# A change to a kernel

A Trainium2 kernel in raw Bass. Each change is traced through the code before it is run; then its result is given, and at the end why.

## The inputs

From the reference program:

~~~python
D_MODEL = 1024
BATCH = 1
SEQ = 1024
DEPTH = 1
DEC_BATCH = 8
DEC_SEQ = 1
PAST_LEN = 8192
PAGE_SIZE = 128
EPS = 1e-6
POOL_GROUPS = 4
POOL_IN = D_MODEL // 2
POOL_GC = POOL_IN // POOL_GROUPS
POOL_OUT_GC = D_MODEL // POOL_GROUPS
POOL_WINDOWS = (2, 4, 8, 16)
POOL_HIST = max(POOL_WINDOWS) - 1
RET_HEADS = 4
RET_DK = D_MODEL // 8
RET_DV = D_MODEL // RET_HEADS
RET_CHUNK = 128
ROPE_BASE = 10000.0
N_GROUPS = 4
EXPERTS_PER_GROUP = 8
N_EXPERTS = N_GROUPS * EXPERTS_PER_GROUP
TOP_K_EXPERT = 2
D_EXPERT = D_MODEL // 4
MOE_BLOCK = 128
QK_W = RET_HEADS * RET_DK
V_W = RET_HEADS * RET_DV
IN_SPLITS = (POOL_IN, POOL_IN + QK_W, POOL_IN + 2 * QK_W, POOL_IN + 2 * QK_W + V_W, POOL_IN + 2 * QK_W + V_W + D_MODEL)
IN_WIDTH = POOL_IN + 2 * QK_W + V_W + 2 * D_MODEL
kernel_name = 'hybrid_pool_retention_hmoe_step'
_drawn_inputs = setup_inputs
def setup_inputs(seed: int = 0) -> dict:
    key = jax.random.key(seed)
    ks = jax.random.split(key, 18)
    def nrm(k, shape, scale):
        return jax.random.normal(k, shape, jnp.float32) * scale
    return {
        'x_prompt': nrm(ks[0], (BATCH, SEQ, D_MODEL), 1.0),
        'x_sample': nrm(ks[1], (DEC_BATCH, DEC_SEQ, D_MODEL), 1.0),
        'state_pool': nrm(ks[2], (DEPTH, DEC_BATCH, POOL_HIST, POOL_IN), 1.0),
        'state_ret': nrm(ks[3], (DEPTH, DEC_BATCH, RET_HEADS, RET_DK, RET_DV), 0.5),
        'g_mix': 1.0 + nrm(ks[4], (DEPTH, D_MODEL), 0.05),
        'w_in': nrm(ks[5], (DEPTH, D_MODEL, IN_WIDTH), D_MODEL ** -0.5),
        'w_pool': nrm(ks[6], (DEPTH, POOL_GROUPS, POOL_GC, POOL_OUT_GC), POOL_GC ** -0.5),
        'pool_scale': 1.0 + nrm(ks[7], (DEPTH, D_MODEL), 0.1),
        'ret_gn': 1.0 + nrm(ks[8], (DEPTH, D_MODEL), 0.05),
        'w_out': nrm(ks[9], (DEPTH, D_MODEL, D_MODEL), D_MODEL ** -0.5),
        'g_ffn': 1.0 + nrm(ks[10], (DEPTH, D_MODEL), 0.05),
        'w_grp': nrm(ks[11], (DEPTH, D_MODEL, N_GROUPS), D_MODEL ** -0.5),
        'w_exp': nrm(ks[12], (DEPTH, D_MODEL, N_GROUPS, EXPERTS_PER_GROUP), D_MODEL ** -0.5),
        'w1': nrm(ks[13], (DEPTH, N_EXPERTS, D_MODEL, D_EXPERT), D_MODEL ** -0.5),
        'w3': nrm(ks[14], (DEPTH, N_EXPERTS, D_MODEL, D_EXPERT), D_MODEL ** -0.5),
        'w2': nrm(ks[15], (DEPTH, N_EXPERTS, D_EXPERT, D_MODEL), D_EXPERT ** -0.5),
        'g_final': 1.0 + nrm(ks[16], (D_MODEL,), 0.05),
    }
def setup_inputs(seed=0):
    import zlib
    import numpy as np
    out = dict(_drawn_inputs(seed))
    spreads = {}
    factors = {}
    for name, (base, spread) in spreads.items():
        noise = np.random.default_rng([zlib.crc32(name.encode()), seed]).standard_normal(out[name].shape)
        drawn = base * np.exp(spread * noise) if base else spread * noise
        out[name] = __import__('jax').numpy.asarray(drawn.astype(out[name].dtype))
    for name, factor in factors.items():
        out[name] = (out[name] * factor).astype(out[name].dtype)
    return out
~~~

## The kernel

This version passes the check below. Parts that the changes do not touch are left out, as marked.

~~~python
from contextlib import ExitStack
import numpy as np
import concourse.bass as bass
from concourse import mybir
F32 = mybir.dt.float32
F32R = mybir.dt.float32r
BF16 = mybir.dt.bfloat16
I32 = mybir.dt.int32
ALU = mybir.AluOpType
ACT = mybir.ActivationFunctionType
AX = mybir.AxisListType.X
P = 128
D = 1024
KT = D // P
SEQ, NB, NTOK = 1024, 8, 1032
NT = 9
CH = SEQ // P
TC = NTOK // 3
H = 4
DV = 256
EPS = 1e-6
HIST = 15
SPAN = HIST + SEQ + 16 * NB
# ... lines 24 to 105 left out
def newton_rsqrt(steps, eng, x, y, half, t, rounds=3):
    steps.do(eng.tensor_scalar(half, x, -0.5, None, ALU.mult))
    for r in range(rounds):
# ... lines 109 to 111 left out
        last = eng.tensor_tensor(y, y, t, ALU.mult)
# ... lines 113 to 115 left out
NEWTON = 12
# ... lines 117 to 125 left out
def step_kernel(nc, x_prompt, x_sample, state_pool, state_ret, g_mix, w_in, w_pool, pool_scale, ret_gn,
# ... lines 127 to 135 left out
    with ExitStack() as ctx:
        def sem(name):
            return ctx.enter_context(nc.semaphore(name))
        banks = [ctx.enter_context(nc.psum_tensor(f"bank{i}", [P, 512], F32)) for i in range(8)]
# ... lines 140 to 144 left out
        small = whole.place("small", [P, 96], F32)
# ... lines 146 to 167 left out
        state = rb.place("state", [P, DV], F32)
        sst = [rb.place(f"sample_state{i}", [P, 2, DV], F32) for i in range(2)]
# ... lines 170 to 187 left out
        ks = nc.alloc_sbuf_tensor_at("ks", [P, P], F32R, offset=rb.where["kz0"])
# ... lines 189 to 272 left out
        STAT, MEAN, VAR, GUESS, HALF, TMP, NOW, GCOL, EPSC, GFCOL = 48, 54, 55, 56, 57, 58, 60, 72, 80, 84
# ... lines 274 to 278 left out
        def root_of_means(act, a, b):
            return act.activation(small[:, MS + a:MS + b], small[:, SS + a:SS + b], ACT.Sqrt,
                                  bias=small[:, EPSC:EPSC + 1])
# ... lines 282 to 284 left out
        HC0 = 2 * P + 16
        def head_tab(h, a, n):
            return hc[:, bass.ds(h, 1), a:a + n].rearrange("p a b -> p (a b)")
# ... lines 288 to 290 left out
        def head_col(j):
            return small[:, NOW + j:NOW + j + 1]
# ... lines 293 to 298 left out
        ss_in = [sem(f"sample_state_in{i}") for i in range(2)]
        ss_out = [sem(f"sample_state_out{i}") for i in range(2)]
        st_out, u_out, fixed_out = sem("state_out"), sem("u_out"), sem("fixed_out")
# ... lines 302 to 313 left out
        by_pe = {n: sem(n) for n in (
            "xt_mm", "g_col_mm", "uqk_mm", "g_mm", "v_mm", "kt_mm", "sc_mm", "o_mm", "kv_mm", "skv_mm", "so_mm",
# ... lines 316 to 318 left out
        by_act = {n: sem(n) for n in (
            "sq_done", "h_hi", "w_hi", "u_ev", "hist_ev", "ut_ev", "kz_ev", "v_ev", "sig_done",
# ... lines 321 to 323 left out
        by_dve = {n: sem(n) for n in (
            "zeroed", "normed", "g_col", "now_ready", "h_lo", "w_lo", "qk_ev", "wp_ready", "pool_ready", "scm_done", "qx_done",
            "state_new", "rstd_done", "o_used", "on_ready", "pg_ready", "kblk_done", "gates_sum", "s_upd",
# ... lines 327 to 333 left out
        S = {**by_pe, **by_act, **by_dve, **by_pool, **by_sp}
# ... lines 335 to 340 left out
        def after(n):
            return max(n, 0) + 1 if isinstance(n, int) else n + 1
        def carried(eng, who):
            eng.sem_inc(carrier[who], 1)
        block = ctx.enter_context(nc.Block())
        def piece(q, h):
            if q < 6:
                j, k = q // 2, 4 * (q % 2)
                col = (0, 512, 1024)[j] + h * P
                return w_in[:, k:k + 4, bass.ds(col, P)], [w[:, j, k:k + 4, :] for w in wuqk], (4, P)
            j, k = (q - 6) // 4, 2 * ((q - 6) % 4)
            col = (1536, 2560, 3584)[j] + h * DV
            return w_in[:, k:k + 2, bass.ds(col, DV)], [w[:, j, k:k + 2, :] for w in wvg], (2, DV)
        def load_piece(eng, q, h, n):
            eng.wait_ge(S["w_lo"], after(n - 2))
# ... lines 356 to 361 left out
        def row_tile(buf, t):
            return buf[:, t, :] if isinstance(t, int) else buf[:, bass.ds(t, 1), :].rearrange("p a n -> p (a n)")
        WOUT0 = 18 * H
        def load_wout(eng, q):
            eng.wait_ge(S["w_lo"], after(WOUT0 + q - 2))
# ... lines 367 to 371 left out
        def round_wout_rest(act, ks):
            for k in ks:
                act.wait_ge(wo_in[k - 3], 16)
                act.activation(wo[k][0][:, :], wo_raw[k - 3][:, :], ACT.Copy).then_inc(S["w_hi"], 1)
        def low_wout_rest(dve, i):
            for k in (3 + i,) if i < 3 else (6, 7):
                dve.wait_ge(S["w_hi"], after(WOUT0 + 6 + k - 2))
                dve.tensor_tensor(wo[k][1][:, :], wo_raw[k - 3][:, :], wo[k][0][:, :], ALU.subtract)\
                    .then_inc(S["w_lo"], 1)
        def wout_half(q, which):
            return wo[q // 2][which][:, (q % 2) * 512:(q % 2 + 1) * 512]
        def round_wout(act, q):
            act.wait_ge(raw_in[q % 3], slot_count(H, q))
            act.activation(wout_half(q, 0), raw[q % 3][:, :], ACT.Copy).then_inc(S["w_hi"], 1)
        def low_wout(dve, q):
            dve.tensor_tensor(wout_half(q, 1), raw[q % 3][:, :], wout_half(q, 0), ALU.subtract)\
                .then_inc(S["w_lo"], 1)
        def of_expert(w, e):
            return w[0, e] if isinstance(e, int) else w[0, bass.ds(e, 1)].rearrange("a d f -> (a d) f")
# ... lines 391 to 399 left out
        def blocks(eng, step):
            for s in range(ROUND):
                step(s, s, 0)
            with eng.Fori(1, ROUNDS) as g:
# ... lines 404 to 417 left out
        def spilled(eng, step, build=None):
            eng.wait_ge(S["spill_known"], after(1))
            many = eng.value_load(spill[0:1, 2 * SPILL:2 * SPILL + 1], min_val=0, max_val=SPILL)
            with eng.If(many > 0):
# ... lines 422 to 424 left out
                with eng.Fori(0, SPILL) as i:
                    live = eng.value_load(spill[0:1, bass.ds(i, 1)], min_val=0, max_val=1)
# ... lines 427 to 438 left out
        def load_mixed(sp, t):
# ... lines 440 to 442 left out
            sp.wait_ge(mix_out[s], 16 * ((5 - s) * (H - 1) + 1) + 16 * (t // 2))
# ... lines 444 to 455 left out
        def first_loads_c(sp, i):
            if i == 0:
                sp.wait_ge(S["v_mm"], after(9 * H))
                load_mixed(sp, 0)
                load_wout_rest(sp)
            elif i == 1:
                sp.wait_ge(S["qk_ev"], after(6 * H))
                load_x(sp, 0)
                load_mixed(sp, 1)
            elif i == 3:
                load_mixed(sp, 2)
                load_x(sp, 1)
        def stage_c_sp(sp):
            sp.wait_ge(S["sum_done"], after(9 * H))
# ... lines 470 to 478 left out
            def weights(b, s, g):
                if is_first(b, 2):
                    sp.wait_ge(S["wo_used"], after(b + 1))
                elif is_first(b, 3):
                    sp.wait_ge(S["w_mm"], after(NT))
                elif is_first(b, 4):
# ... lines 485 to 487 left out
                else:
                    sp.wait_ge(S["up_used"], after(KT * (b - SLOTS + 1)))
                    if not isinstance(b, int):
                        carried(sp, "sp")
# ... lines 492 to 494 left out
                if not is_first(b, SLOTS + 1):
                    sp.wait_ge(S["down_used"], after(4 * (b - SLOTS)))
                    if not isinstance(b, int):
                        carried(sp, "sp")
# ... lines 499 to 503 left out
            def more(b, i):
                sp.wait_ge(S["down_used"], after(4 * b))
                carried(sp, "sp")
                e = sp.value_load(spill[0:1, bass.ds(i + SPILL, 1)], min_val=0, max_val=NE - 1)
# ... lines 508 to 520 left out
        def stage_c_act(act):
            act.wait_ge(S["v_mm"], after(9 * H))
# ... lines 523 to 535 left out
            def mean(t):
                act.wait_ge(S["x2_done"], after(2 * t + 2))
                act.wait_ge(S["sq2_done"], after(t))
                act.activation(junk_c[:, :], x2[:, t, :], ACT.Square, scale=D ** -0.5,
                               accum_out=small[:, SS + t:SS + t + 1]).then_inc(S["sq2_done"], 1)
# ... lines 541 to 581 left out
            def y_out_of_psum(b, s2):
# ... lines 583 to 587 left out
                for n in range(2):
                    if end:
                        act.wait_ge(S["down_used"], after(4 * b + 2 * n + 2))
                    act.activation(yb[s2][:, n * 512:(n + 1) * 512], banks[5 + n][:, :], ACT.Identity,
                                   scale=slot_w[:, bass.ds(b, 1)]).then_inc(S["y_ev"], 1)
# ... lines 593 to 622 left out
            act.activation(small[:, EPSC + 1:EPSC + 2], small[:, EPSC:EPSC + 1], ACT.Silu)
# ... lines 624 to 641 left out
            act.activation(small[:, EPSC + 1:EPSC + 2], small[:, EPSC:EPSC + 1], ACT.Sqrt)
            for n in range(NT):
# ... lines 644 to 646 left out
                act.activation(junk_f[r, :], x2[r, ORDER[n], :], ACT.Square, scale=D ** -0.5,
                               accum_out=small[r, SS + n:SS + n + 1]).then_inc(S["sq3_done"], 1)
# ... lines 649 to 652 left out
        def three(pe, out, lhs, rhs, first, last):
            pe.matmul(out, lhs[0], rhs[0], start=first, stop=False)
            pe.matmul(out, lhs[0], rhs[1], start=False, stop=False)
            return pe.matmul(out, lhs[1], rhs[0], start=False, stop=last)
        def stage_c_pe(pe, last_samples):
            pe.wait_ge(S["sig_done"], after(9 * H))
# ... lines 659 to 668 left out
            def out_product(t, ks):
                s = t % 2
                if ks[0] == 0:
                    pe.wait_ge(S["m_lo"], after(2 * t + 2))
                    pe.wait_ge(S["x2_done"], after(2 * (t - 1)))
                for k in ks:
                    if t == 0:
                        pe.wait_ge(S["w_lo"], after(WOUT0 + (2 * k + 2 if k < 3 else 4 + k)))
# ... lines 677 to 683 left out
                if ks[-1] == KT - 1:
# ... lines 685 to 716 left out
            def listing(t):
                pe.wait_ge(S["hot_done"], after(t + 1))
                for j in range(2):
                    for a in range(2):
                        mm = pe.matmul(banks[2][:, 0:NE], slot_hot[:, t, j, :], planes[:, t, a, j, :],
# ... lines 722 to 734 stand in the diff
            for t in range(1, NT):
                if t < CH:
                    mixed_over(t + 1)
                out_product(t, range(0, 1))
# ... lines 739 to 775 left out
            def up(b, slot, s2, ks=range(KT)):
                pe.wait_ge(S["a_done"], after(b - 1))
                out = banks[2 + s2][:, :].rearrange("p (j f) -> p j f", j=2)
                for k in ks:
# ... lines 780 to 841 left out
        def stage_c_dve(dve):
            steps = Steps(dve, steps_c)
            do = steps.do
# ... lines 845 to 855 left out
            def norm(t):
                s, rs = t % 2, small[:, RS + t:RS + t + 1]
                dve.wait_ge(S["root2_done"], after(t + 1))
                do(rsqrt_columns(steps, dve, *(small[:, at + t:at + t + 1] for at in (SS, MS, HX, RS, TX))))
# ... lines 860 to 865 left out
            def fold_router():
                dve.wait_ge(S["gf_mm"], after(1))
                do(dve.tensor_copy(small[:, GFCOL:GFCOL + KT], banks[7][:, 0:KT]))
                dve.tensor_tensor(wr[:, :, :], wr[:, :, :], along(small[:, GFCOL:GFCOL + KT], 36), ALU.mult)\
# ... lines 870 to 875 left out
            def picks(t):
# ... lines 877 to 885 left out
                do(dve.tensor_reduce(le, wide[:, :].rearrange("p (g e) -> p e g", g=4), AX, ALU.add))
                do(first_of(le, m1, eq8, rev8, rank, hots[:, 0:8]))
                do(dve.scalar_tensor_tensor(out=le2, in0=hots[:, 0:8], scalar=-3e38, in1=le, op0=ALU.mult, op1=ALU.add))
# ... lines 889 to 895 left out
                dve.tensor_tensor(both_b[:, t, :], chosen[:, 2 * t, :], chosen[:, 2 * t + 1, :], ALU.add)\
# ... lines 897 to 903 left out
                else:
                    dve.wait_ge(S["before_done"], after(t))
                    dve.tensor_tensor(before_b[:, t + 1, :], before_b[:, t, :], both_b[:, t, :], ALU.add)\
                        .then_inc(S["before_done"], 1)
            def places(t):
# ... lines 909 to 913 left out
                do(dve.tensor_reduce(pos[:, 2 * t:2 * t + 2], tmp_pos[:, :, :], AX, ALU.add))
# ... lines 915 to 917 left out
            def add_x(t):
# ... lines 919 to 921 left out
                for n in range(2):
                    half = slice(n * 512, (n + 1) * 512)
                    dve.tensor_tensor(x2[:, t, half], banks[4 - 2 * s + n][:, :], xr[s][:, half], ALU.add)\
                        .then_inc(S["x2_done"], 1)
            dve.wait_ge(S["on_ready"], after(9 * H))
# ... lines 927 to 944 left out
            do(dve.tensor_scalar(idx_pair[:, 0:NE], banks[2][:, 0:NE], 4096.0, None, ALU.add))
            do(dve.tensor_scalar(idx_tok[:, 0:NE], idx_pair[:, 0:NE], 1, None, ALU.logical_shift_right))
            dve.sem_inc(S["routed"], 1)
            rs_all = small[:, RS:RS + NT]
# ... lines 949 to 952 left out
            def pair_weights():
                total, pg, e12 = vec[:, 2, :], vec[:, 7, :], vec[:, 6, :]
                dve.wait_ge(S["exp_done"], after(2))
                dve.tensor_reduce(pg, e4[:, :, :], AX, ALU.add)
                do(dve.tensor_scalar(total, e12, 1.0, None, ALU.add))
# ... lines 958 to 974 left out
            def slot_weights():
                dve.wait_ge(S["list_mm"], after(2))
                dve.tensor_reduce(slot_w[:, 0:NE], banks[7][:, 0:3 * NE].rearrange("p (a e) -> p e a", a=3), AX, ALU.add)\
# ... lines 978 to 1030 left out
            st.do(dve.tensor_reduce(ov_vec[:, 0, 0:1], ov_wide[:, :, :].rearrange("p e k -> p (e k)"), AX, ALU.add))
            dve.tensor_copy(spill[:, 2 * SPILL:2 * SPILL + 1], ov_vec[:, 0, 0:1]).then_inc(S["spill_known"], 1)
            def spill_list():
                ov, ovend, ovstart = (ov_vec[:, i, 0:NE] for i in (1, 2, 3))
                q, rem, blk = (ov_vec[:, i, 0:2 * NT] for i in (4, 5, 6))
                st.do(dve.tensor_reduce(ov, ov_wide[:, :, :], AX, ALU.add))
                st.do(dve.tensor_tensor_scan(ovend, misc[:, ONES:ONES + NE], ov, 0.0, ALU.mult, ALU.add))
# ... lines 1038 to 1040 left out
                st.do(dve.tensor_reduce(q, ov_t8[:, :, :], AX, ALU.add))
                st.do(dve.scalar_tensor_tensor(out=rem, in0=q, scalar=-128.0, in1=pos[:, :], op0=ALU.mult, op1=ALU.add))
# ... lines 1043 to 1046 left out
                st.do(dve.tensor_reduce(blk, ov_tmp[:, :, :], AX, ALU.add))
                st.do(dve.tensor_tensor(blk, blk, q, ALU.add))
# ... lines 1049 to 1062 left out
                st.do(dve.tensor_reduce(ov, ov_w[:, :, :], AX, ALU.add) if NE == SPILL else
                      dve.tensor_reduce(ov[:, 0:SPILL], ov_w[:, :, :], AX, ALU.add))
# ... lines 1065 to 1068 left out
                st.do(dve.tensor_reduce(slot_w[:, NE:NBLK], banks[0][:, 3 * SPILL:6 * SPILL]
                                        .rearrange("p (a e) -> p e a", a=3), AX, ALU.add))
                st.do(dve.tensor_scalar(gap, banks[0][:, 0:SPILL], -4096.0, 4096.0, ALU.mult, ALU.add))
                st.do(dve.tensor_scalar(pair, banks[0][:, 2 * SPILL:3 * SPILL], 2.0 * P, None, ALU.mult))
                st.do(dve.tensor_tensor(pair, pair, banks[0][:, SPILL:2 * SPILL], ALU.add))
                st.do(dve.tensor_tensor(idx_pair[:, NE:NBLK], gap, pair, ALU.add))
# ... lines 1075 to 1086 left out
            def scale_rows(n):
                r, t = rows_of(n), ORDER[n]
                for half in halves_of(n):
                    dve.scalar_tensor_tensor(out=x2[r, t, half], in0=x2[r, t, half], scalar=small[r, RS + n:RS + n + 1],
# ... lines 1091 to 1093 left out
            for kind, n in TAIL:
                if kind == "norm":
                    a, b = NORM_GROUPS[n]
                    dve.wait_ge(S["root3_done"], after(n + 1))
                    many.do(rsqrt_columns(many, dve, *(small[:, at + a:at + b] for at in (SS, MS, HX, RS, TX))))
                else:
                    scale_rows(n)
        def stage_c_pool(pool):
# ... lines 1102 to 1114 left out
            def gather(b, slot, used, index):
                if not is_first(b, SLOTS):
                    pool.wait_ge(xg_in[slot], 16 * (used - 1))
                    carried(pool, "pool")
                    pool.wait_ge(S["xt2_mm"], after(2 * (b - SLOTS + 1)))
                    carried(pool, "pool")
                elif is_first(b, SLOTS) and slot == SLOTS - 1:
                    pool.wait_ge(x2_out, 16 * NT)
                pool.tensor_copy(index[:, :], idx_tok[:, bass.ds(b, 1)]).then_inc(S["icol_done"], 1)
                pool.wait_ge(S["icol_done"], after(b + 1))
                carried(pool, "pool")
                pool.indirect_dma_start(
                    out=xg[slot][:, :], out_offset=None, in_=h2_d,
                    in_offset=bass.IndirectOffsetOnAxis(ap=index[:, :], axis=0),
                    bounds_check=NTOK - 1, oob_is_err=False).then_inc(xg_in[slot], 16)
            def scatter(b, s2, index):
                if is_first(b, 1):
                    pool.wait_ge(x2_out, 16 * NT)
                else:
                    pool.wait_ge(sum_out, 16 * b)
                    carried(pool, "pool")
                pool.wait_ge(S["y_ev"], after(2 * b + 2))
                carried(pool, "pool")
                pool.indirect_dma_start(
                    out=sum_d, out_offset=bass.IndirectOffsetOnAxis(ap=index[:, :], axis=0),
                    in_=yb[s2][:, :], in_offset=None,
                    bounds_check=NTOK - 1, oob_is_err=False, compute_op=ALU.add).then_inc(sum_out, 16)
# ... lines 1142 to 1148 left out
            def more(b, i):
                pool.wait_ge(S["xt2_mm"], after(2 * b))
                carried(pool, "pool")
                pool.wait_ge(sum_out, 16 * b)
                carried(pool, "pool")
# ... lines 1154 to 1156 left out
                carried(pool, "pool")
# ... lines 1158 to 1161 left out
        def _(sp):
# ... lines 1163 to 1191 left out
            def states(d, h, g):
                return d[0, 2 * g:2 * g + 2, bass.ds(h, 1)].rearrange("b a d v -> d (b a) v")
            def store_states(h, g):
                sp.wait_ge(S["s_upd"], after(4 * h + g + 1))
                carried(sp, "sp")
                sp.dma_start(states(ret_s, h, g), sst[g % 2][:, :, :]).then_inc(ss_out[g % 2], 16)
            def load_states(h, g):
                if g >= 2:
                    sp.wait_ge(S["so_mm"], after(4 * h + g - 1))
                    carried(sp, "sp")
                    sp.wait_ge(ss_out[g % 2], 32 * h + 16)
                    carried(sp, "sp")
# ... lines 1204 to 1214 stand in the diff
                store_states(h, 3)
                for s, v in ((ss_out[0], 32), (ss_out[1], 32), (st_out, 16), (u_out, 32)):
                    sp.wait_ge(s, v * h + v)
                    carried(sp, "sp")
                sp.sem_inc(S["head_stored"], 1)
            def head(h, first, last):
                if not first:
# ... lines 1222 to 1224 left out
                    tail(h - 1, pieces)
                    sp.wait_ge(S["o_mm"], after(8 * h))
                    carried(sp, "sp")
                sp.dma_start(hist[0:NB * HIST, :], state_pool[0].rearrange("b r c -> (b r) c")
                             [:, bass.ds(h * P, P)]).then_inc(misc_in, 16)
                if not first:
                    sp.wait_ge(S["wp_ready"], after(h))
                    carried(sp, "sp")
                sp.dma_start(wp_raw[:, :], w_pool[0, bass.ds(h, 1)].rearrange("a c d -> (a c) d"))\
                    .then_inc(misc_in, 16)
                sp.dma_start(ps_b[:, :], pool_scale[0:1, bass.ds(h * DV, DV)].to_broadcast([P, DV]))\
# ... lines 1236 to 1242 left out
                if not first:
                    sp.wait_ge(S["so_mm"], after(4 * h))
                    carried(sp, "sp")
                for g in range(2):
                    load_states(h, g)
                sp.wait_ge(S["ut_ev"], after(h + 1))
                carried(sp, "sp")
# ... lines 1250 to 1259 stand in the diff
            head(H - 1, False, True)
            tail(H - 1, lambda i: first_loads_c(sp, i))
            sp.wait_ge(fixed_out, 16)
            stage_c_sp(sp)
# ... lines 1264 to 1276 left out
        def _(act):
            begin(act, by_act)
            act.wait_ge(S["zeroed"], after(1))
            act.activation(small[:, TX:TX + 1], small[:, SS:SS + 1], ACT.Sqrt).then_inc(S["sq_done"], 1)
            def square(t):
                act.wait_ge(rows_in[t], 32 if t == CH else 16)
                act.wait_ge(S["sq_done"], after(t + 1))
                act.activation(junk_a[:, :], xall[:, t, :], ACT.Square, scale=D ** -0.5,
                               accum_out=small[:, SS + t:SS + t + 1]).then_inc(S["sq_done"], 1)
            def high_group(g, ks):
                at = group_cols(g)
                for k in ks:
                    act.wait_ge(S["xt_mm"], after(KT * g + k + 1))
                    act.activation(hT[0][:, k, at], turned(g, k)[:, 0:at.stop - at.start], ACT.Identity,
                                   scale=small[:, GCOL + k:GCOL + k + 1]).then_inc(S["h_hi"], 1)
# ... lines 1292 to 1311 left out
            def between_u(n):
# ... lines 1313 to 1317 left out
                elif n == 1:
# ... lines 1319 to 1326 left out
            def head(h, first, last):
                act.wait_ge(S["v_mm"], after(9 * h))
                for n in range(3):
                    if first:
# ... lines 1331 to 1347 left out
                for q in range(16 if first else 15, 18):
                    round_piece(act, q, h, None)
                act.wait_ge(S["ht_mm"], after(h + 1))
                tail = line[0][:, HIST + SEQ:SPAN].rearrange("p (b s) -> p b s", s=16)
                act.activation(tail[:, :, 0:HIST], banks[4][:, 0:NB * HIST].rearrange("p (b s) -> p b s", b=NB),
# ... lines 1353 to 1357 left out
                act.wait_ge(S["now_ready"], after(h + 1))
                for c in range(NT):
# ... lines 1360 to 1364 left out
                    if c < CH:
                        act.activation(kz[c % 2][:, :], banks[4][:, 0:P], ACT.Identity, scale=head_col(0))\
                            .then_inc(S["kz_ev"], 1)
                    else:
                        act.activation(ks[:, :], banks[4][:, 0:P], ACT.Copy, scale=P ** -0.5).then_inc(S["kz_ev"], 1)
# ... lines 1370 to 1376 left out
                    act.wait_ge(S["v_mm"], after(9 * h + c + 1))
                    if c < 2:
                        act.wait_ge(S["so_mm"], after(4 * h))
                    else:
# ... lines 1381 to 1387 stand in the diff
                        act.activation(vs[64:P, :], banks[2][64:P, 0:DV], ACT.Copy)
                        act.activation(vs[32:64, :], banks[2][64:Q3, 0:DV], ACT.Copy).then_inc(S["v_ev"], 1)
                        act.wait_ge(S["gates_sum"], after(h + 1))
                        act.activation(sg[0][Q3:P, :], sg[0][Q3:P, :], ACT.Sigmoid).then_inc(S["sig_done"], 1)
            head(0, True, False)
            with act.Fori(1, H - 1) as h:
                head(h, False, False)
            head(H - 1, False, True)
            stage_c_act(act)
        @block.tensor
        def _(pe):
# ... lines 1399 to 1401 left out
            def h_over(g):
                for ks in (range(0, 6), range(6, KT)):
                    for t in range(3 * g, 3 * g + 3) if g < 2 else (CH, 6, 7):
                        if ks[0] == 0:
                            pe.wait_ge(S["normed"], after((t if g < 2 else CH) + 1))
                        at = (t % 3) * P if t < CH else 2 * P - (P - NB)
                        for k in ks:
# ... lines 1409 to 1412 left out
            def attend_samples(h, n):
                def grow(g):
                    pe.wait_ge(S["s_upd"], after(4 * h + g - 1))
                    for i in range(2):
                        mm = pe.matmul(banks[2 + g % 2][:, i * DV:(i + 1) * DV], kblk[:, 2 * g + i, :], vs[:, :],
                                       start=True, stop=True)
                    mm.then_inc(S["skv_mm"], 1)
                def read(g):
                    pe.wait_ge(S["s_upd"], after(4 * h + g + 1))
                    for i in range(2):
                        b = 2 * g + i
# ... lines 1424 to 1441 stand in the diff
                        h_over(i // 2)
                    if i == 0:
                        pe.wait_ge(S["g_col"], after(1))
                    elif i >= 2:
# ... lines 1446 to 1448 left out
                    for k in range(KT):
                        if tc == 0 and k % 4 == 0:
                            pe.wait_ge(S["w_lo"], after(2 * j + k // 4 + 1))
# ... lines 1452 to 1460 left out
            def head(h, first):
                if first:
                    first_products()
                for n in range(9 if not first else 0):
# ... lines 1465 to 1468 left out
                    elif n < 5:
# ... lines 1470 to 1472 left out
                    if tc == 0:
                        pe.wait_ge(S["w_lo"], after(18 * h + 2 * (j + 1)))
# ... lines 1475 to 1479 left out
                    if n == 5:
                        pe.wait_ge(misc_in, 48 * h + 48)
                        pe.wait_ge(S["kz_ev"], after(9 * h))
# ... lines 1483 to 1489 left out
                def before(c):
                    pe.wait_ge(S["kz_ev"], after(9 * h + c))
                    at = c * P
                    if c == CH:
                        pe.wait_ge(S["scm_done"], after(8 * h + 8))
                        pe.transpose(banks[4][:, 0:P], kw[:, :], ident).then_inc(S["kt_mm"], 1)
                        return
                    pe.transpose(banks[4][:, 0:P], kT[:, at:at + P], ident).then_inc(S["kt_mm"], 1)
                    if c == 0:
                        pe.wait_ge(S["ut_ev"], after(h + 1))
                        pe.wait_ge(S["qk_ev"], after(6 * h + 6))
# ... lines 1501 to 1513 stand in the diff
                    if c == CH:
                        gates = gates[:, :].rearrange("p (a n) -> p a n", a=2)
                        for k in range(KT):
                            x = hs[:, HSTEP * k:HSTEP * k + P]
                            for wi in range(2):
                                first, last = k == 0 and wi == 0, k == KT - 1 and wi == 1
                                g = pe.matmul(gates, x, wvg[wi][:, 1:3, k, :], start=first, stop=last)
                                m = pe.matmul(v[:, 0:DV], x, wvg[wi][:, 0, k, :], start=first, stop=last)
                        g.then_inc(S["g_mm"], 1)
                        m.then_inc(S["v_mm"], 1)
# ... lines 1524 to 1537 stand in the diff
                    pe.wait_ge(S["pool_ready"], after(h + 1))
                    pe.matmul(banks[6][:, DV:2 * DV], line[1][:, HIST + c * P:HIST + (c + 1) * P], wp[:, :],
                              start=True, stop=True)
                    pe.wait_ge(S["scm_done"], after(8 * h + c + 1))
                    pe.wait_ge(S["v_ev"], after(9 * h + c + 1))
                    o = pe.matmul(banks[6][:, 0:DV], scm[s][:, :], vb[s][:, :], start=True, stop=(c == 0))
                    if c > 0:
                        pe.wait_ge(S["qx_done"], after(7 * h + c))
                        pe.wait_ge(S["state_new"], after(8 * h + c))
                        o = pe.matmul(banks[6][:, 0:DV], qx[s][:, :], state[:, :], start=False, stop=True)
                    o.then_inc(S["o_mm"], 1)
                    pe.wait_ge(S["kz_ev"], after(9 * h + c + 1))
                    pe.wait_ge(S["state_new"], after(8 * h + c))
                    pe.matmul(banks[7][:, 0:DV], kz[s][:, :], vb[s][:, :], start=True, stop=True)\
                        .then_inc(S["kv_mm"], 1)
# ... lines 1553 to 1565 stand in the diff
            _, (hi, lo), (k, w) = piece(q, 0)
            dve.tensor_tensor(lo, raw[q % 3][:, :].rearrange("p (k n) -> p k n", k=k), hi, ALU.subtract)\
                .then_inc(S["w_lo"], 1)
        def low_in_place(dve, q):
            j, k = (q - 6) // 4, 2 * ((q - 6) % 4)
            dve.tensor_tensor(wvg[1][:, j, k:k + 2, :], wvg_raw[:, j, k:k + 2, :], wvg[0][:, j, k:k + 2, :],
                              ALU.subtract).then_inc(S["w_lo"], 1)
        @block.vector
        def _(dve):
            begin(dve, by_dve)
            steps = Steps(dve, steps_dve)
            steps.do(dve.memset(line[0][:, 0:HIST], 0.0))
            steps.do(dve.memset(ps32[:, :], 0.0))
            steps.do(dve.memset(small[:, :], 1.0))
            steps.do(dve.memset(small[:, EPSC:EPSC + 1], EPS))
            front = Steps(dve, steps_front)
            dve.sem_inc(S["zeroed"], 1)
            def normalise(a, b, roots):
                dve.wait_ge(S["root_done"], after(roots))
                front.do(rsqrt_columns(front, dve, *(small[:, at + a:at + b] for at in (SS, MS, HX, RS, TX))))
                for t in range(a, b):
                    dve.tensor_scalar(xall[:, t, :], xall[:, t, :], small[:, RS + t:RS + t + 1], None, ALU.mult)\
                        .then_inc(S["normed"], 1)
            def low_group(g, ks):
                at = group_cols(g)
                for k in ks:
                    dve.wait_ge(S["h_hi"], after(KT * g + k + 1))
                    dve.scalar_tensor_tensor(out=hT[1][:, k, at], in0=turned(g, k)[:, 0:at.stop - at.start],
                                             scalar=small[:, GCOL + k:GCOL + k + 1], in1=hT[0][:, k, at],
# ... lines 1595 to 1599 left out
            dve.tensor_copy(small[:, GCOL:GCOL + KT], banks[0][:, 0:KT]).then_inc(S["g_col"], 1)
# ... lines 1601 to 1613 left out
            before_heads = steps.n
            def between_qk(n):
# ... lines 1616 to 1618 left out
                elif n == 2:
# ... lines 1620 to 1623 left out
                elif n > 2:
                    for q in ((7, 8, 9), (10, 11, 12, 13, 14, 15), (16, 17))[n - 3]:
                        low_first(q)
            per_head, per_tail = 167, 5 + NEWTON
            def finish(h, c):
                r = slice(0 if c < CH else Q3, P)
                s = c % 2
                if c < CH:
                    dve.wait_ge(S["o_mm"], after(8 * h + c + 1))
                else:
                    dve.wait_ge(S["so_mm"], after(4 * h + 4))
                dve.wait_ge(S["sig_done"], after(9 * h + c + 1))
                dve.wait_ge(S["sum_done"], after(9 * h + c))
                o = banks[6][r, 0:DV]
                dve.tensor_tensor(pgate[r, :], banks[6][r, DV:2 * DV], sg[s][r, 0:DV], ALU.mult)\
                    .then_inc(S["pg_ready"], 1)
                steps.do(dve.bn_stats(small[r, STAT:STAT + 6], o))
                carried(dve, "dve")
                steps.do(dve.bn_aggr(small[r, MEAN:MEAN + 2], small[r, STAT:STAT + 6]))
                steps.do(dve.tensor_scalar(small[r, VAR:VAR + 1], small[r, VAR:VAR + 1], EPS, None, ALU.add))
                steps.do(rsqrt_guess(steps, dve, small[r, VAR:VAR + 1], small[r, GUESS:GUESS + 1], bits[r, 9:10]))
            def finish_rest(h, c):
# ... lines 1646 to 1648 left out
                newton_rsqrt(steps, dve, small[r, VAR:VAR + 1], small[r, GUESS:GUESS + 1], small[r, HALF:HALF + 1],
                             small[r, TMP:TMP + 1]).then_inc(S["rstd_done"], 1)
                dve.wait_ge(S["rstd_done"], after(9 * h + c + 1))
                dve.tensor_scalar(onorm[r, :], o, small[r, MEAN:MEAN + 1], small[r, GUESS:GUESS + 1],
                                  ALU.subtract, ALU.mult).then_inc(S["o_used"], 1)
# ... lines 1654 to 1671 stand in the diff
                    steps.n = per_tail
                else:
                    def lows(g):
# ... lines 1675 to 1686 stand in the diff
                        if n > 3:
                            between_qk(n - 3)
                        i, j, tc = [(i, j, tc) for i, (j, tc) in enumerate(FIRST) if j > 0][n - 3]
                    dve.wait_ge(S["uqk_mm"], after(9 * h + i + 1))
                    dve.wait_ge(S["qk_ev"], after(6 * h + n - 3))
                    bank, dst = banks[i % 2], (qT, kT)[j - 1]
                    at = slice(tc * TC, (tc + 1) * TC)
                    dve.tensor_tensor(dst[:, at], bank[:, 0:TC], cs[:, 0, at], ALU.mult)
# ... lines 1695 to 1701 stand in the diff
                def scores(c):
                    dve.wait_ge(S["sc_mm"], after(8 * h + c + 1))
                    if c > 1:
                        dve.wait_ge(S["o_mm"], after(8 * h + c - 1))
                    dve.tensor_tensor(scm[c % 2][:, :], banks[5][:, 0:P], head_tab(h, 0, P), ALU.mult)\
                        .then_inc(S["scm_done"], 1)
                    if c > 0:
                        dve.tensor_tensor(qx[c % 2][:, :], qT[:, c * P:(c + 1) * P], head_tab(h, P, P), ALU.mult)\
                            .then_inc(S["qx_done"], 1)
                def pool_means():
# ... lines 1712 to 1714 left out
                    steps.do(dve.tensor_tensor(a[:, 1:SPAN], u[:, 1:SPAN], u[:, 0:SPAN - 1], ALU.add))
                    for level, (src, dst, lo, gap) in enumerate(((a, b, 3, 2), (b, a, 7, 4), (a, b, 15, 8))):
                        steps.do(dve.scalar_tensor_tensor(
                            out=dst[:, lo:SPAN], in0=src[:, lo - gap:SPAN - gap], scalar=head_col(4 + level),
                            in1=src[:, lo:SPAN], op0=ALU.mult, op1=ALU.add))
                    steps.do(dve.tensor_tensor(b[:, HIST:HIST + 16], b[:, HIST:HIST + 16],
                                               head_tab(h, 2 * P, 16), ALU.mult))
                    steps.do(dve.scalar_tensor_tensor(
                        out=a[:, HIST:SPAN], in0=b[:, HIST:SPAN], scalar=head_col(3), in1=u[:, HIST:SPAN],
                        op0=ALU.mult, op1=ALU.subtract))
                    dve.tensor_copy(ps32[:, 24:32], a[:, HIST + SEQ + HIST:SPAN:16]).then_inc(S["pool_ready"], 1)
                def grow_state(c):
                    dve.wait_ge(S["kv_mm"], after(8 * h + c + 1))
                    if c == 0:
                        dve.wait_ge(S["head_stored"], after(h))
                        ins = dve.tensor_copy(state[:, :], banks[7][:, 0:DV])
                    else:
                        dve.wait_ge(S["state_new"], after(8 * h + c))
                        ins = dve.scalar_tensor_tensor(out=state[:, :], in0=state[:, :], scalar=head_col(1),
                                                       in1=banks[7][:, 0:DV], op0=ALU.mult, op1=ALU.add)
                    ins.then_inc(S["state_new"], 1)
                for c in range(NT):
# ... lines 1737 to 1749 left out
                    if c == CH:
                        dve.wait_ge(S["kz_ev"], after(9 * h + 9))
                        steps.do(dve.scalar_tensor_tensor(out=ks[32:64, :], in0=banks[4][32:64, 0:P], scalar=P ** -0.5,
                                                          in1=ks[32:64, :], op0=ALU.mult, op1=ALU.subtract))
                        dve.tensor_tensor(kblk[:, :, :], ks[:, :].unsqueeze(1).to_broadcast([P, NB, P]),
# ... lines 1755 to 1757 left out
                        dve.wait_ge(S["g_mm"], after(9 * h + 9))
                        steps.do(dve.tensor_copy(sg[0][Q3:P, :], banks[1][64:Q3, :]))
# ... lines 1760 to 1762 left out
                        dve.tensor_tensor(sg[0][Q3:P, :], sg[0][Q3:P, :], banks[1][Q3:P, :], ALU.add)\
                            .then_inc(S["gates_sum"], 1)
                    if c > 0:
                        grow_state(c - 1)
                        finish(h, c - 1)
                        finish_rest(h, c - 1)
                assert steps.n == per_head, steps.n
            head(0, True, False)
            with dve.Fori(1, H - 1) as h:
                head(h, False, False)
            head(H - 1, False, True)
            steps.round_(before_heads - per_tail, H, per_head)
            def lows(g):
# ... lines 1776 to 1782 stand in the diff
        def _(pool):
            begin(pool, by_pool)
            pool.wait_ge(gains_in, 16)
            def head(h):
                for c in range(NT + 1):
                    if c < NT:
                        s = c % 2
                        pool.wait_ge(S["sig_done"], after(9 * h + c + 1))
                        carried(pool, "pool")
                        pool.tensor_tensor(sgn[s], sgn[s], gn_b[:, bass.ds(h * DV, DV)],
                                           ALU.mult).then_inc(S["sgn_done"], 1)
                    if c == 0:
                        continue
                    c1 = c - 1
                    s = c1 % 2
                    pool.wait_ge(S["on_ready"], after(9 * h + c1 + 1))
                    carried(pool, "pool")
                    if c1 >= 2:
                        pool.wait_ge(mix_out[s], 16 * ((5 - s) * h + (c1 - 2) // 2 + 1))
                        carried(pool, "pool")
                    pool.tensor_tensor(mixed[s][:, :], onorm[:, :], pgate[:, :], ALU.add).then_inc(S["sum_done"], 1)
                    pool.wait_ge(S["sum_done"], after(9 * h + c1 + 1))
                    carried(pool, "pool")
                    if c1 < CH:
                        dst, src = mixed_d[c1 * P:(c1 + 1) * P, bass.ds(h * DV, DV)], mixed[s][:, :]
                    else:
                        dst, src = mixed_d[SEQ:NTOK, bass.ds(h * DV, DV)], mixed[s][120:P, :]
                    pool.dma_start(dst, src).then_inc(mix_out[s], 16)
                for s in range(2):
                    pool.wait_ge(mix_out[s], 16 * (5 - s) * (h + 1))
                    carried(pool, "pool")
            with pool.Fori(0, H) as h:
# ... lines 1815 to 1818 left out
_OUTS = [(1, SEQ, D), (NB, 1, D), (1, 1, HIST, 512), (1, 1, H, P, DV), (1, NB, HIST, 512), (1, NB, H, P, DV)]
# ... lines 1820 to 1837 left out
~~~

## The check

Each version is built for the chip and then run in the instruction-level simulator with its race detector on. The run must end, and the outputs must be finite and agree with the reference within bounds. A version can fail by a data race, a semaphore race, a deadlock, NaN or inf, wrong values, a read of memory that it has not written, or a refusal by the build. The simulator fills memory that was never written with NaN and refuses most reads of bytes that still belong to an earlier tile. The race detector takes semaphore waits and drains, with what follows from them, as order. Queue order serves between TensorE's matmuls and transposes, except in the row-tile case below; on another engine it does not order a compute instruction's write after an earlier compute instruction's read, whatever the distance. It also counts as data races, when nothing orders them, two engines on one PSUM bank and 32-partition quadrant, reads included; two matmuls from different row tiles of one tiling mode into one bank and quadrant; and two Pool instructions in which different Q7 cores both read or both write the same 16 partitions, the cores being counted from each operand's start partition. A wait on an engine's compute instruction covers its earlier compute instructions. Most reads of SBUF or PSUM bytes last written under another tensor's name are refused, padding included.

## Change 1, to the kernel above

~~~diff
--- before.py
+++ after.py
@@ -722,13 +722,13 @@
                                        start=(t + j + a == 0), stop=(t == CH and j + a == 2))
                 if t == CH:
                     mm.then_inc(S["list_mm"], 1)
-            last_samples(0)
+            last_samples(1)
             mixed_over(0)
-            last_samples(1)
+            last_samples(3)
             pe.wait_ge(S["kz_ev"], after(9 * H))
             pe.wait_ge(S["scm_done"], after(8 * H))
             out_product(0, range(3))
-            for n in range(2, 5):
+            for n in range(4, 7):
                 last_samples(n)
             mixed_over(1)
             out_product(0, range(3, KT))
@@ -1204,11 +1204,15 @@
                 sp.dma_start(sst[g % 2][:, :, :], states(state_ret, h, g)).then_inc(ss_in[g % 2], 16)
             def tail(h, between):
                 between(0)
+                sp.wait_ge(S["state_new"], after(8 * h + 8))
+                carried(sp, "sp")
+                sp.dma_start(ret_p[0, 0, bass.ds(h, 1)].rearrange("a d v -> (a d) v"), state[:, :])\
+                    .then_inc(st_out, 16)
+                between(1)
                 store_states(h, 0)
-                between(1)
                 store_states(h, 1)
+                between(2)
                 load_states(h, 2)
-                between(2)
                 load_states(h, 3)
                 between(3)
                 store_states(h, 2)
@@ -1250,10 +1254,6 @@
                 sp.dma_start(pool_p[0, 0, :, bass.ds(h * P, P)], uout[P - HIST:P, 0, :]).then_inc(u_out, 16)
                 sp.dma_start(pool_s[0, :, HIST - 1:HIST, bass.ds(h * P, P)].rearrange("b a c -> (b a) c"),
                              uout[15:P:16, 1, :]).then_inc(u_out, 16)
-                sp.wait_ge(S["state_new"], after(8 * h + 8))
-                carried(sp, "sp")
-                sp.dma_start(ret_p[0, 0, bass.ds(h, 1)].rearrange("a d v -> (a d) v"), state[:, :])\
-                    .then_inc(st_out, 16)
             head(0, True, False)
             with sp.Fori(1, H - 1) as h:
                 head(h, False, False)
@@ -1381,7 +1381,7 @@
                         act.wait_ge(S["kv_mm"], after(8 * h + c - 1))
                     if c < CH:
                         act.activation(vb[c % 2][:, :], banks[2 + c % 2][:, 0:DV], ACT.Copy).then_inc(S["v_ev"], 1)
-                        act.wait_ge(S["on_ready"], after(9 * h + c - 1))
+                        act.wait_ge(S["on_ready"], after(9 * h + max(c - 1, 0)))
                         act.activation(sg[c % 2][:, :], banks[(9 + c) % 2][:, :], ACT.Sigmoid)\
                             .then_inc(S["sig_done"], 1)
                     else:
@@ -1424,18 +1424,18 @@
                         mm = pe.matmul(banks[6][Q3:P, 0:DV], qm[:, b, :], sst[g % 2][:, i, :],
                                        start=(b == 0), stop=(b == NB - 1))
                     mm.then_inc(S["so_mm"], 1)
-                if n == 0:
+                if n == 1:
                     pe.wait_ge(S["kblk_done"], after(h + 1))
                     pe.wait_ge(S["v_ev"], after(9 * h + 9))
                     grow(0)
                     grow(1)
-                elif n <= 4:
-                    if n == 1:
+                elif 3 <= n <= 6:
+                    if n == 3:
                         pe.wait_ge(S["o_used"], after(9 * h + 8))
                         pe.matmul(banks[6][Q3:P, DV:2 * DV], ps32[:, :], wp[:, :], start=True, stop=True)
-                    read(n - 1)
-                    if n <= 2:
-                        grow(n + 1)
+                    read(n - 3)
+                    if n <= 4:
+                        grow(n - 1)
             def first_products():
                 for i, (j, tc) in enumerate(FIRST):
                     if i in (0, 2, 4):
@@ -1501,13 +1501,15 @@
                     pe.wait_ge(S["scm_done"], after(8 * h + c))
                     pe.matmul(banks[5][:, 0:P], kT[:, at:at + P], qT[:, at:at + P], start=True, stop=True)\
                         .then_inc(S["sc_mm"], 1)
-                def project(c):
-                    if c == 0:
-                        pe.wait_ge(S["w_lo"], after(18 * h + 18))
-                    if c >= 2:
+                def project(c, ks=range(KT)):
+                    if ks[0] > 0:
+                        pass
+                    elif c >= 2:
                         pe.wait_ge(S["sig_done"], after(9 * h + c - 1))
                         pe.wait_ge(S["v_ev"], after(9 * h + c - 1))
                     else:
+                        if c == 0:
+                            pe.wait_ge(S["w_lo"], after(18 * h + 18))
                         pe.wait_ge(S["s_upd"], after(4 * h))
                         pe.wait_ge(S["qk_ev"], after(6 * h + 5 + c))
                     gates, v = banks[(9 + c) % 2], banks[2 + c % 2]
@@ -1524,14 +1526,15 @@
                         return
                     at = c * P
                     gates = gates[:, :].rearrange("p (a n) -> p a n", a=2)
-                    for k in range(KT):
+                    for k in ks:
                         x = [t[:, k, at:at + P] for t in hT]
                         for xi, wi in ((0, 0), (0, 1), (1, 0)):
                             first, last = k == 0 and xi + wi == 0, k == KT - 1 and xi == 1
                             g = pe.matmul(gates, x[xi], wvg[wi][:, 1:3, k, :], start=first, stop=last)
                             m = pe.matmul(v[:, 0:DV], x[xi], wvg[wi][:, 0, k, :], start=first, stop=last)
-                    g.then_inc(S["g_mm"], 1)
-                    m.then_inc(S["v_mm"], 1)
+                    if ks[-1] == KT - 1:
+                        g.then_inc(S["g_mm"], 1)
+                        m.then_inc(S["v_mm"], 1)
                 def attend(c):
                     s = c % 2
                     pe.wait_ge(S["o_used"], after(9 * h + c))
@@ -1553,13 +1556,18 @@
                 for c in range(NT):
                     if c == 0:
                         project(0)
-                    before(c)
-                    if c > 0:
+                        before(0)
+                    elif c == 1:
+                        project(1, range(0, 4))
+                        before(1)
+                        project(1, range(4, KT))
+                        attend(0)
+                    else:
+                        before(c)
                         project(c)
-                    if c > 0:
                         attend(c - 1)
             head(0, True)
-            with pe.Fori(1, H) as h:
+            for h in range(1, H):
                 head(h, False)
             stage_c_pe(pe, lambda n: attend_samples(H - 1, n))
         def low_piece(dve, q):
@@ -1654,18 +1662,13 @@
                 dve.wait_ge(S["o_used"], after(9 * h + c + 1))
                 dve.wait_ge(S["sgn_done"], after(9 * h + c + 1))
                 dve.tensor_tensor(onorm[r, :], onorm[r, :], sgn[s][r], ALU.mult).then_inc(S["on_ready"], 1)
-            def tail(h, between):
-                n = steps.n
-                for g in range(4):
-                    dve.wait_ge(S["skv_mm"], after(4 * h + g + 1))
-                    dve.wait_ge(ss_in[g % 2], 32 * h + 16 * (g // 2) + 16)
-                    dve.scalar_tensor_tensor(
-                        out=sst[g % 2][:, :, :], in0=sst[g % 2][:, :, :], scalar=head_col(2),
-                        in1=banks[2 + g % 2][:, :].rearrange("p (a n) -> p a n", a=2), op0=ALU.mult, op1=ALU.add)\
-                        .then_inc(S["s_upd"], 1)
-                    between(g)
-                finish(h, CH)
-                assert steps.n - n == per_tail - NEWTON, steps.n - n
+            def update(h, g):
+                dve.wait_ge(S["skv_mm"], after(4 * h + g + 1))
+                dve.wait_ge(ss_in[g % 2], 32 * h + 16 * (g // 2) + 16)
+                dve.scalar_tensor_tensor(
+                    out=sst[g % 2][:, :, :], in0=sst[g % 2][:, :, :], scalar=head_col(2),
+                    in1=banks[2 + g % 2][:, :].rearrange("p (a n) -> p a n", a=2), op0=ALU.mult, op1=ALU.add)\
+                    .then_inc(S["s_upd"], 1)
             def head(h, first, last):
                 steps.round_(before_heads - per_tail, h, per_head)
                 if first:
@@ -1675,12 +1678,18 @@
                         for q in range(6 + 3 * g, 9 + 3 * g):
                             dve.wait_ge(S["w_hi"], after(18 * h + q + 1))
                             low_piece(dve, q)
-                    tail(h - 1, lows)
-                dve.wait_ge(S["kz_ev"], after(9 * h))
-                dve.wait_ge(S["s_upd"], after(4 * h))
+                    lows(0)
+                    update(h - 1, 0)
+                    update(h - 1, 1)
+                    lows(1)
+                    lows(2)
+                def now_columns():
+                    dve.wait_ge(S["kz_ev"], after(9 * h))
+                    dve.wait_ge(S["s_upd"], after(4 * h))
+                    dve.tensor_copy(small[:, NOW:NOW + 8], head_tab(h, HC0, 8)).then_inc(S["now_ready"], 1)
                 if first:
                     between_qk(0)
-                dve.tensor_copy(small[:, NOW:NOW + 8], head_tab(h, HC0, 8)).then_inc(S["now_ready"], 1)
+                    now_columns()
                 for n in range(3, 9):
                     i, j, tc = n, n // 3, n % 3
                     if first:
@@ -1695,7 +1704,16 @@
                     dve.tensor_tensor(rot[0:64, :], bank[64:P, 0:TC], cs[64:P, 1, at], ALU.mult)
                     steps.do(dve.tensor_tensor(rot[64:P, :], bank[0:64, 0:TC], cs[0:64, 1, at], ALU.mult))
                     dve.tensor_tensor(dst[:, at], dst[:, at], rot[:, :], ALU.add).then_inc(S["qk_ev"], 1)
-                    if n == 3 and not first:
+                    if first:
+                        continue
+                    if n in (3, 4):
+                        update(h - 1, n - 1)
+                    elif n == 5:
+                        lows(3)
+                    elif n == 6:
+                        finish(h - 1, CH)
+                        now_columns()
+                    elif n == 7:
                         finish_rest(h - 1, CH)
                 dve.wait_ge(misc_in, 48 * h + 48)
                 dve.tensor_tensor(wp[:, :], wp_raw[:, :], ps_b[:, :], ALU.mult).then_inc(S["wp_ready"], 1)
@@ -1776,7 +1794,10 @@
                 low_wout_rest(dve, g)
                 if g == 0:
                     low_mixed(dve, 0)
-            tail(H - 1, lows)
+            for g in range(4):
+                update(H - 1, g)
+                lows(g)
+            finish(H - 1, CH)
             finish_rest(H - 1, CH)
             stage_c_dve(dve)
         @block.gpsimd
~~~

### Trace

1. The diff in order.
   - PE stage C: `last_samples` arguments renumber 0,1,2–4 to 1,3,4–6.
   - SP `tail`: the `ret_p` store of `state` moves in from the end of `head`; `between(1)` goes before `store_states(h, 0)` and `between(2)` before `load_states(h, 2)`.
   - ACT: the `on_ready` wait for `sg` at c=0 becomes 9h instead of 9h-1.
   - PE `attend_samples`: growth at n=1, reads at n=3..6, growth 2,3 at n=3,4 (banks 2, 3, 6).
   - PE `project` takes `ks`; c=1 is split around `before(1)`; the Fori becomes a Python loop.
   - DVE: `tail` is split into `update`; lows, updates, `finish`, `now_columns` and `finish_rest` spread over the q/k loop. The last tail is written out.

2. Stage C renumbering. `last_samples(n)` calls `attend_samples(H - 1, n)`. Old 0 (grow 0,1) is now 1. Old 1 (ps32 product, read 0, grow 2) is now 3. Old 2,3,4 are 4,5,6: read(1)+grow(3), read(2), read(3). The instructions and their places are the same.

3. Are n=5 and n=6 reached in the ordinary heads? The call to `attend_samples` inside the n loop is left out. The old body's `elif n <= 4` filters larger n, which fits a call for all nine, but the line is not printed.

4. Cycle test, head h (samples of h-1, updates counted from 4(h-1)).
   - PE n=1: grow(0), grow(1) need `kblk_done` and `v_ev` 9h, both from head h-1. Neither depends on DVE's new head.
   - DVE: lows(0), update 0, update 1 take `skv_mm` 1 and 2 from PE n=1. Then lows(1), lows(2), and n=3 waits `uqk_mm` 9h+4.
   - PE n=3: read(0) needs `s_upd` 1, grow(2) needs 1. Both are met before DVE's n=3.
   - SP load 2 needs `so_mm` 1, from PE n=3. DVE then does update(2) after its q/k 3.
   - PE n=4: read(1) needs 2 and grow(3) needs 2; load 3 needs `so_mm` 2. DVE does update(3) after its q/k 4, which needs only product 4.
   - PE n=5: read(2) needs 3 updates. `misc_in` 48h+48 needs SP past `store_states(h - 1, 3)`, so update(3), which needs nothing from PE n=5.
   - PE n=6: read(3) needs 4. DVE's n=6 then calls `finish`, waiting `so_mm` 4.
   
   No cycle here.

5. Could weight loading close one? The `pieces` body is left out. DVE's lows(0) now precedes update 0, lows 1 and 2 precede product 3, and lows(3) follows n=5. On SP, between(2) needs only `s_upd` 2 before it, where it formerly also needed load 2's `so_mm` 1. That is a weaker demand, so rounding of early pieces is not held behind PE n=3. between(3) follows load 3, which needs PE n=4, hence ACT's second u eviction. ACT's rounding of 15..17 comes after that loop (`range(16 if first else 15, 18)`). The printed lines give no circle.

6. Bank reuse. grow(2) into bank 2 waits for update(0); grow(3) into bank 3 waits for update(1). `project(0)` and `project(1)` write banks 2 and 3 only after `s_upd` 4h. Bank 6 quadrant 3: the ps32 product waits `o_used` 9(h-1)+8. DVE's `finish` waits all four reads, and `attend(0)` waits `o_used` 9h, which comes from `finish_rest` at n=7. Ordered.

7. Removed wait: DVE formerly waited `kz_ev` 9h and `s_upd` 4h before overwriting `qT` and `kT`. Who still reads them from head h-1? The PE transposes and score products precede product 3 on PE, and the DVE waits for that product's `uqk_mm`. A wait on an engine's compute instruction covers its earlier compute instructions. DVE's own `qx` reads are covered through `qx_done`, waited for by PE, and then `uqk_mm`. The printed ACT reads are of PSUM bank 4, not `kT`.

8. `NOW` columns. Updates use `head_col(2)` of h-1, and the last is after n=4; `now_columns` runs at n=6 behind `kz_ev` 9h (ACT's `head_col(0)` reads) and `s_upd` 4h (DVE's reads, including `grow_state`). `finish` shows no column read. New readers: ACT waits `now_ready`; DVE's own `pool_means` comes after the n=7, n=8 steps.

9. lows(0) writes `wvg[1]` before any `skv_mm` wait. Does PE still read the old low part? lows waits `w_hi`; ACT's head begins with `act.wait_ge(S["v_mm"], after(9 * h))`, so head h-1's gate and value products are over.

10. `sg[0]` at c=0. `finish(h-1, CH)` reads `sg[0]`, and `sgn` is multiplied into `onorm` in `finish_rest` at n=7. `now_ready` at n=6 would not cover the latter. `after(9 * h + max(c - 1, 0))` gives 9h at c=0, which does. DVE's n=7 does not need ACT's c=0, so it stays reachable.

11. Step counts. `finish` spends 5 steps and `finish_rest` 12, both still inside the head, so `per_head` 167 is unchanged; head 0 starts at `per_tail`. Values continue across heads, and the closing tail starts at round H.

12. Split project(1). gates go to bank 0, v to bank 3; `before(1)` writes banks 4 and 5. The Trainium skill's PSUM page states that a first matmul clears bits for its own bank only, so the open groups keep their sums. `first` is true only at k=0 and the increments come only with `ks[-1] == 7`. The second half's skipped waits were made by the first half. The CH branch keeps its own loop. In the Python loop h is an int, which `after` accepts.

13. SP `ret_p`. `state_new` 8h+8 is waited; `st_out` 16h+16 is waited before `head_stored`, which gates the overwrite at c=0. The last head is covered by `tail(H - 1, ...)`.

14. `between(1)` in the last tail now issues `load_x(0)` and `load_mixed(1)` without an `s_upd` wait before it. Could their buffers lie over something read late in head H-1? `first_loads_c` still waits `v_mm` 9H and `qk_ev` 6H. The placements and lines 440–442 and 444–455 are left out, so this stays undecided.

15. Weighing: no printed line yields a fault. The riskiest new access is `finish(h-1, CH)` reading bank 6 and `sg[0]` late in the next head; `attend(0)`'s `o_used` wait and ACT's `on_ready` 9h close it. The residual risk is overlaid buffers in step 14 and the unseen piece schedule. The forecast is a pass.

Verdict before the run: it passes the check (chance of passing: 80 in 100).

### Result

The version passed the check. It also gave the right result on a Trainium2 chip.

## Why change 1 passed

A near version failed with a data race:

~~~text
RaceCondition: Single-core race (core 0)
WRITE(sg0_84) without proper synchronization with prior op READ(sg0_84) which is DVE instruction #373, but this WRITE is only synchronized with DVE instructions through #358.
Prior Instruction I-10154 : DVE TensorTensor wait:S[sgn_done]>=R[DVE_tmp_10045] out=[dt.float32@onorm_90_set+24576:[[256, 32], [1, 256]]] in=[dt.float32@onorm_90_set+24576:[[256, 32], [1, 256]], dt.float32@sg0_84_set+49408:[[512, 32], [1, 256]]] op=AluOpType.mult  update:S[on_ready]++1
[cut]
~~~

From that version to this one:

~~~diff
--- before.py
+++ after.py
@@ -1382,5 +1382,5 @@
                     if c < CH:
                         act.activation(vb[c % 2][:, :], banks[2 + c % 2][:, 0:DV], ACT.Copy).then_inc(S["v_ev"], 1)
-                        act.wait_ge(S["on_ready"], after(9 * h + c - 1))
+                        act.wait_ge(S["on_ready"], after(9 * h + max(c - 1, 0)))
                         act.activation(sg[c % 2][:, :], banks[(9 + c) % 2][:, :], ACT.Sigmoid)\
                             .then_inc(S["sig_done"], 1)
~~~

The place most easily broken is `sg[0]` at the start of the next head. `finish_rest(h - 1, CH)` reads it in `dve.tensor_tensor(onorm[r, :], onorm[r, :], sgn[s][r], ALU.mult)`, and ACT's c=0 Sigmoid of head h overwrites it.

In the kernel before the change, that multiply followed q/k n=3. ACT waits for `v_mm` 9h+1, and `project(0)` waits for `qk_ev` 6h+5, the increment of n=7, so the multiply was covered without `on_ready`. The change moves it behind n=7's increment. `now_ready` is at n=6 and `kt_mm` precedes the `qk_ev` 6h+6 wait in `before(0)`, so neither covers it.

The near version kept `after(9 * h + c - 1)`, which at c=0 demands 9h-1 chunks, one short of the sample chunk. Its message names that read: a TensorTensor with `S[sgn_done]` and `S[on_ready]++1` on 32 partitions, offset 49408 = 96·512+256, so partitions 96 to 127. Cover ends at #358, likely n=7's add, and the read is #373. The writer is cut; likely the c=0 Sigmoid. `after(9 * h + max(c - 1, 0))` demands 9h there and changes only c=0. The checker's rule decides: between two engines it takes only semaphore waits and drains, with what follows from them, as order, so a wait must cover the read.

The trace in hindsight. The forecast was right. Step 10 decided it: it found that `now_ready` at n=6 misses the multiply at n=7, and that 9h at c=0 closes it. It did not name the old cover, `qk_ev` 6h+5 through `project(0)`, which moving the multiply from n=3 to n=7 removed.



Steps 3, 5 and 14 rested on left-out lines: the call of `attend_samples`, the `pieces` body with the u evictions, and the buffer placements. The pass settles for the simulator that no cycle arose from the piece schedule and that the earlier `between(1)` loads raced with nothing; the chip run gave the right result but proves no ordering.

To carry over. When a reader is moved later on its engine, list every wait that covered it at its old place, including indirect ones such as `qk_ev` through `v_mm`, and check that the next writer's wait count still reaches it at the first trip.
